# A change to a kernel

A Trainium2 kernel in Tile. Each change is traced through the code before it is run; then its result is given, and at the end why.

## The inputs

From the reference program:

~~~python
D_MODEL = 1024
BATCH = 1
SEQ = 2048
DEPTH = 1
GRID_W = 64
HEAD_DIM = 64
A_HEADS = D_MODEL // (2 * HEAD_DIM)
A_KV_HEADS = A_HEADS // 4
A_WINDOW = 128
A_BLOCK = 128
B_HEADS = D_MODEL // (2 * HEAD_DIM)
B_KH_MAX = 8
B_KW = 16
D_FF = 4 * D_MODEL
EPS = 1e-6
A_WIDTH = A_HEADS * HEAD_DIM
A_KV_WIDTH = A_KV_HEADS * HEAD_DIM
B_WIDTH = B_HEADS * HEAD_DIM
IN_WIDTH = A_WIDTH + 2 * A_KV_WIDTH + 3 * B_WIDTH + 2 * D_MODEL
kernel_name = "hybrid_window_gqa_natten_gated_encoder"
_drawn_inputs = setup_inputs
def setup_inputs(seed: int = 0) -> dict:
    key = jax.random.key(seed)
    ks = jax.random.split(key, 14)
    f32 = jnp.float32
    def nrm(k, shape, scale):
        return jax.random.normal(k, shape, f32) * scale
    return {
        "x": nrm(ks[0], (BATCH, SEQ, D_MODEL), 1.0),
        "norm_mix": 1.0 + nrm(ks[1], (DEPTH, D_MODEL), 0.02),
        "w_in": nrm(ks[2], (DEPTH, D_MODEL, IN_WIDTH), D_MODEL ** -0.5),
        "b_gate": nrm(ks[3], (DEPTH, 2 * D_MODEL), 0.01),
        "sink": nrm(ks[4], (DEPTH, A_HEADS), 0.5),
        "rpb": nrm(ks[5], (DEPTH, B_HEADS, 2 * B_KH_MAX - 1, 2 * B_KW - 1), 0.1),
        "w_proj_a": nrm(ks[6], (DEPTH, A_WIDTH, D_MODEL), A_WIDTH ** -0.5),
        "w_proj_b": nrm(ks[7], (DEPTH, B_WIDTH, D_MODEL), B_WIDTH ** -0.5),
        "w_out": nrm(ks[8], (DEPTH, D_MODEL, D_MODEL), D_MODEL ** -0.5),
        "norm_mlp": 1.0 + nrm(ks[9], (DEPTH, D_MODEL), 0.02),
        "w_up": nrm(ks[10], (DEPTH, D_MODEL, D_FF), D_MODEL ** -0.5),
        "w_down": nrm(ks[11], (DEPTH, D_FF, D_MODEL), D_FF ** -0.5),
        "norm_final": 1.0 + nrm(ks[12], (D_MODEL,), 0.02),
    }
def setup_inputs(seed=0):
    import zlib
    import numpy as np
    out = dict(_drawn_inputs(seed))
    spreads = {}
    factors = {'norm_mix': 8.0,
     'b_gate': 39.19,
     'sink': 8.0,
     'rpb': 6.998,
     'norm_mlp': 9.203,
     'norm_final': 8.252}
    for name, (base, spread) in spreads.items():
        noise = np.random.default_rng([zlib.crc32(name.encode()), seed]).standard_normal(out[name].shape)
        drawn = base * np.exp(spread * noise) if base else spread * noise
        out[name] = __import__('jax').numpy.asarray(drawn.astype(out[name].dtype))
    for name, factor in factors.items():
        out[name] = (out[name] * factor).astype(out[name].dtype)
    return out
~~~

## The kernel

This version passes the check below.

~~~python
from contextlib import ExitStack, nullcontext
import concourse.bass as bass
import concourse.tile as tile
from concourse import mybir
from concourse.masks import make_identity
from concourse._compat import with_exitstack
F32 = mybir.dt.float32
F32R = mybir.dt.float32r
AF = mybir.ActivationFunctionType
ALU = mybir.AluOpType
PSUM = bass.MemoryType.PSUM
DRAM = bass.MemoryType.DRAM
D = 1024
S = 2048
HD = 64
AH = 8
BH = 8
FF = 4096
EPS = 1e-6
P = 128
KC = D // P
NB = 4
BT = 512
ROWS = 32
GW = 64
NEG = -1.0e30
O_QA, O_KA, O_VA, O_QB, O_KB, O_VB, O_GA, O_GB = 0, 512, 640, 768, 1280, 1792, 2304, 3328
B_R0 = [0, 4, 12, 20]
B_NR = [12, 16, 16, 12]
B_C0 = [0, 8, 24, 40]
B_W = [24, 32, 32, 24]
B_USE = [(0, 1), (0, 2), (0, 2), (1, 2), (1, 2), (2, 2), (2, 2), (3, 1)]
T_ROWS = 26
T_RO = 12
T_COFF = [8, 8, 8, 15]
T_W = [24, 32, 32, 24]
JT = [0, 1, 1, 2]
IT = [0, 1, 1, 2]
def bias_layout():
    off, at = {}, 0
    start = []
    for j in (0, 1, 3):
        start.append(at)
        for i in (0, 1, 3):
            off[(JT[j], IT[i])] = at - start[-1]
            at += B_NR[i] * B_W[j]
        start.append(at)
    return off, start, at
def host_constants():
    import numpy as np
    q = np.arange(128)[:, None]
    k = np.arange(384)[None, :] - 128
    dist = np.abs(q - k)
    da = np.where(dist <= 128, -dist.astype(np.float32), np.float32(NEG)).astype(np.float32)
    off, start, total = bias_layout()
    mb = np.zeros((128, total), np.float32)
    at = 0
    for j in (0, 1, 3):
        for i in (0, 1, 3):
            r = 8 * i + np.arange(8)[::-1]
            c = 16 * j + np.arange(16)[::-1]
            kr = B_R0[i] + np.arange(B_NR[i])
            kc = B_C0[j] + np.arange(B_W[j])
            rs = np.clip(r - 4, 0, ROWS - 8)
            cs = np.clip(c - 8, 0, GW - 16)
            okr = (kr[None] >= rs[:, None]) & (kr[None] < rs[:, None] + 8)
            okc = (kc[None] >= cs[:, None]) & (kc[None] < cs[:, None] + 16)
            ok = okr[:, None, :, None] & okc[None, :, None, :]
            n = B_NR[i] * B_W[j]
            mb[:, at : at + n] = np.where(ok.reshape(128, n), np.float32(0), np.float32(NEG))
            at += n
    return da, mb
@with_exitstack
def encoder_layer(ctx, tc, x, norm_mix, w_in, b_gate, sink, rpb, w_pa, w_pb, w_out,
                  norm_mlp, w_up, w_down, norm_final, dist_a, mask_b, out):
    nc = tc.nc
    V, A, G, PE, SY = nc.vector, nc.scalar, nc.gpsimd, nc.tensor, nc.sync
    def pool(name, side=None, space=None, stack=None):
        kw = {"reuse_waits": "tile"} if space is not DRAM else {}
        if side:
            kw["side"] = side
        if space:
            kw["space"] = space
        return (stack or ctx).enter_context(tc.tile_pool(name=name, bufs=1, **kw))
    cp = pool("cp", side="left")
    wp = pool("wp", side="right")
    dp = pool("dp", space=DRAM)
    pp = pool("pp", space=PSUM)
    n_ps = [0]
    def psum(tag, bufs):
        n_ps[0] += 1
        return pp.tile([P, 512], F32, tag=tag, bufs=bufs, name=f"{tag}_{n_ps[0]}")
    n_t = [0]
    def T(pl, shape, dt, tag, bufs):
        n_t[0] += 1
        return pl.tile(shape, dt, tag=tag, bufs=bufs, name=f"{tag}_{n_t[0]}")
    ident = cp.tile([P, P], F32, name="ident")
    make_identity(nc, ident)
    g_mix = cp.tile([P, KC], F32, name="g_mix")
    g_mlp = cp.tile([P, KC], F32, name="g_mlp")
    bg = cp.tile([P, 16], F32, name="bg")
    sink_t = cp.tile([P, AH], F32, name="sink_t")
    power = cp.tile([P, 1], F32, name="power")
    G.memset(power, -0.5)
    warm = cp.tile([P, 1], F32, name="warm")
    G.memset(warm, 1.0)
    A.activation(warm, warm, AF.Square)
    def flipped(t):
        (step, n), _ = t.ap
        return bass.AP(t.tensor, t.offset + P - 1, [[step, n], [P, 4], [-16, 8], [-1, 16]])
    def bcast(ap1d, n):
        return bass.AP(ap1d.tensor, ap1d.offset, [[0, P], [1, n]])
    qs_a = [dp.tile([2, P, S], F32, name=f"qs_a{t}") for t in range(4)]
    qs_b = [dp.tile([2, P, S], F32, name=f"qs_b{t}") for t in range(4)]
    ks_a = dp.tile([2, P, S], F32, name="ks_a")
    ks_b = [dp.tile([2, P, S], F32, name=f"ks_b{t}") for t in range(4)]
    vs_a = dp.tile([S, 2, P], F32, name="vs_a")
    vs_b = dp.tile([S, BH, P], F32, name="vs_b")
    zg = [[dp.tile([2, D, BT], F32, name=f"zg{b}")] for b in range(NB)]
    y_a = [dp.tile([256, S], F32, name=f"y_a{g}") for g in range(2)]
    y_b = [dp.tile([P, S], F32, name=f"y_b{t}") for t in range(4)]
    x2d = [dp.tile([BT, D], F32, name=f"x2d{b}") for b in range(NB)]
    tabs = [dp.tile([BH, T_ROWS * w], F32, name=f"tab{n}") for n, w in enumerate((24, 32, 24))]
    pending = []
    def put(dst, src):
        pending.append((dst, src))
    def flush(keep=0):
        while len(pending) > keep:
            A.dma_start(*pending.pop(0))
    def split_weights(raw, hl):
        A.copy(hl[:, 0], raw)
        G.tensor_tensor(out=hl[:, 1], in0=raw, in1=hl[:, 0].bitcast(F32), op=ALU.subtract)
    def slice_of(parts, pl=wp):
        raw = T(wp, [P, KC, P], F32, "raw", 2)
        at = 0
        for ap, n in parts:
            SY.dma_start(raw[:, at : at + n, :], ap.rearrange("(k p) f -> p k f", p=P))
            at += n
        hl = T(pl, [P, 2, KC, P], F32R, "whl", 2 if pl is wp else 1)
        split_weights(raw, hl)
        return hl
    def cols(w, c, n=P):
        return w[:, c : c + n]
    def mm3(ps, lh, ll, rh, rl, first, last):
        PE.matmul(ps, lh, rh, start=first, stop=False)
        PE.matmul(ps, lh, rl, start=False, stop=False)
        PE.matmul(ps, ll, rh, start=False, stop=last)
    def feature_tile(ps, hl, pages):
        hi, lo = pages
        for k in range(KC):
            mm3(ps, hl[:, 0, k, :], hl[:, 1, k, :], hi[k // 4][:, k % 4, :], lo[k // 4][:, k % 4, :],
                k == 0, k == KC - 1)
    last_dma = [None]
    def load_tile(pl, tag, bufs, rows):
        t = T(pl, [P, D], F32, tag, bufs)
        last_dma[0] = SY.dma_start(t, rows).ins
        return t
    def rstd_of(pl, t):
        st = T(pl, [P, 4], F32, "st", 4)
        junk = T(pl, [P, 512], F32, "junk", 1)
        for n in range(2):
            A.activation(junk, t[:, n * 512 : (n + 1) * 512], AF.Square, accum_out=st[:, n : n + 1])
        r = st[:, 2 : 3]
        V.scalar_tensor_tensor(out=r, in0=st[:, 0:1], scalar=D * EPS, in1=st[:, 1:2], op0=ALU.add, op1=ALU.add)
        G.tensor_tensor(out=r, in0=r, in1=power, op=ALU.pow)
        return r
    def normalised(pl, tiles):
        for t in tiles:
            V.tensor_scalar(t, t, rstd_of(pl, t), float(D) ** 0.5, ALU.mult, ALU.mult)
    def transposed(tiles, gain, pages, banks):
        hi, lo = pages
        for k in range(KC):
            ps = psum(*banks[k % len(banks)])
            for t in range(4):
                PE.transpose(ps[:, t * P : (t + 1) * P], tiles[t][:, k * P : (k + 1) * P], ident)
            h, l = hi[k // 4][:, k % 4, :], lo[k // 4][:, k % 4, :]
            A.activation(h, ps, AF.Copy, scale=gain[:, k : k + 1])
            V.scalar_tensor_tensor(out=l, in0=ps, scalar=gain[:, k : k + 1], in1=h.bitcast(F32),
                                   op0=ALU.mult, op1=ALU.subtract)
    def pages_of(pl, tag, bufs):
        return ([T(pl, [P, 4, BT], F32R, tag, bufs) for _ in range(2)],
                [T(pl, [P, 4, BT], F32R, tag, bufs) for _ in range(2)])
    s_h1 = ExitStack()
    s_h0 = ExitStack()
    s_x = ExitStack()
    h1 = pool("h1", side="left", stack=s_h1)
    h0 = pool("h0", side="left", stack=s_h0)
    xp = pool("xp", side="left", stack=s_x)
    xf = x[0]
    hp = []
    def make_h(b):
        pg = pages_of(h1 if b else h0, "hT", 12 if b else 4)
        tiles = [load_tile(xp, "xin", 8, xf[b * BT + t * P : b * BT + (t + 1) * P]) for t in range(4)]
        if b == 0:
            with tc.issue_after(last_dma[0]), nc.allow_non_contiguous_dma(reason="small per-feature vectors"):
                SY.dma_start(g_mix, norm_mix[0].rearrange("(k p) -> p k", p=P))
                SY.dma_start(g_mlp, norm_mlp[0].rearrange("(k p) -> p k", p=P))
                SY.dma_start(bg, b_gate[0].rearrange("(k p) -> p k", p=P))
                SY.dma_start(sink_t, bcast(sink[0], AH))
        normalised(xp, tiles)
        transposed(tiles, g_mix, pg, (("pt", 2), ("s", 2), ("pt", 2), ("s", 2), ("av", 1)))
        hp.append(pg)
    def qk_tile(pl, col, dst, scale, tiled=False, whl=wp):
        hl = slice_of([(cols(w_in[0], col), KC)], whl)
        yield
        for b in range(NB):
            ps = psum("mm", 3)
            feature_tile(ps, hl, hp[b])
            th = T(wp, [P, BT], F32, "z", 2)
            tl = T(pl, [P, BT], F32, "el", 2)
            if tiled:
                pv = ps.rearrange("p (r j c) -> p j r c", r=8, j=4)
                hv, lv, hr, lr = (flipped(t) for t in (th, tl, th.bitcast(F32R), tl.bitcast(F32R)))
                A.copy(hr, pv)
                V.tensor_tensor(out=lr, in0=pv, in1=hv, op=ALU.subtract)
            else:
                A.activation(th.bitcast(F32R), ps, AF.Copy, scale=scale)
                V.scalar_tensor_tensor(out=tl.bitcast(F32R), in0=ps, scalar=scale, in1=th,
                                       op0=ALU.mult, op1=ALU.subtract)
            flush()
            for e in range(2):
                for z, t in enumerate((th, tl)):
                    put(dst[e, z * 64 : z * 64 + 64, b * BT : (b + 1) * BT], t[e * 64 : e * 64 + 64, :])
            yield
    def v_tile(pl, col, dst):
        hl = slice_of([(cols(w_in[0], col), KC)])
        yield
        for b in range(NB):
            ps = psum("mm", 3)
            feature_tile(ps, hl, hp[b])
            vt = T(wp, [P, BT], F32, "z", 2)
            A.copy(vt, ps)
            p2 = psum("mm", 3)
            for t in range(4):
                PE.transpose(p2[:, t * P : (t + 1) * P], vt[:, t * P : (t + 1) * P], ident)
            flush()
            v2 = T(pl, [P, 4, 2, 2, 64], F32, "v2", 1)
            p2v = p2.rearrange("p (t e d) -> p t e d", t=4, e=2)
            A.copy(v2[:, :, :, 0].bitcast(F32R), p2v)
            V.tensor_tensor(out=v2[:, :, :, 1].bitcast(F32R), in0=p2v, in1=v2[:, :, :, 0], op=ALU.subtract)
            put(dst[b * BT : (b + 1) * BT].rearrange("(t p) e d -> p t (e d)", p=P),
                v2.rearrange("p t e z d -> p t (e z d)"))
            yield
    make_h(0)
    first = [qk_tile(xp, O_KA, ks_a, 1.0), v_tile(xp, O_VA, vs_a), qk_tile(xp, O_QA, qs_a[0], 0.125, whl=xp)]
    for f in first:
        next(f)
    for b in range(NB):
        if b + 1 < NB:
            make_h(b + 1)
        for f in first:
            next(f, None)
    for f in first:
        next(f, None)
    flush()
    s_x.close()
    s_a = ExitStack()
    ap_ = pool("ap", side="left", stack=s_a)
    rp = rpb[0]
    for n, (w, lo_rel) in enumerate(((24, -8), (32, -8), (24, -15))):
        tb = T(ap_, [BH, T_ROWS, w], F32, "v2", 1)
        G.memset(tb, 0.0)
        ncol = min(w, 15 - lo_rel + 1)
        first = 15 + lo_rel
        SY.dma_start(tb[:, T_RO - 7 : T_RO + 8, 0:ncol], rp[:, :, first : first + ncol])
        SY.dma_start(tabs[n], tb.rearrange("h r w -> h (r w)"))
    dist = T(ap_, [P, 384], F32, "dist", 1)
    SY.dma_start(dist, dist_a)
    bias_a = [None] * 2
    def make_bias_a(g):
        t = T(ap_, [P, 4, 384], F32, "biasa", 1)
        for h in range(4):
            G.tensor_scalar(t[:, h], dist, 2.0 ** -(4 * g + h + 1), 1.0, ALU.mult, ALU.mult)
        bias_a[g] = t
    done = []
    def attn_a(g, i):
        c0, c1 = (1 if i == 0 else 0), (2 if i == 15 else 3)
        lo, hi = c0 * P, c1 * P
        n = hi - lo
        base = (i - 1) * P
        q = T(ap_, [P, 4, P], F32R, "qa", 2)
        for t in range(2):
            SY.dma_start(q[:, 2 * t : 2 * t + 2, :].bitcast(F32),
                         qs_a[2 * g + t][:, :, i * P : (i + 1) * P].rearrange("e p t -> p e t"))
        ka = T(ap_, [P, 2, 384], F32R, "ka", 2)
        SY.dma_start(ka[:, 0, lo:hi].bitcast(F32), ks_a[g, :, base + lo : base + hi])
        SY.dma_start(ka[0:64, 1, lo:hi].bitcast(F32), ks_a[g, 64:128, base + lo : base + hi])
        SY.dma_start(ka[64:128, 1, lo:hi].bitcast(F32), ks_a[g, 0:64, base + lo : base + hi])
        v = T(ap_, [P, 3, P], F32R, "va", 3)
        SY.dma_start(v[:, c0:c1, :].bitcast(F32),
                     vs_a[base + lo : base + hi, g, :].rearrange("(c p) d -> p c d", p=P))
        s = T(ap_, [P, 4, 384], F32, "sa", 3)
        st = T(ap_, [P, 5, 4], F32, "sta", 4)
        mx, nm, sm, es, ri = (st[:, k, :] for k in range(5))
        for h in range(4):
            ps = psum("s", 2)
            PE.matmul(ps[:, :n], q[:, h, :], ka[:, 0, lo:hi], start=True, stop=False)
            PE.matmul(ps[:, :n], q[:, h, :], ka[:, 1, lo:hi], start=False, stop=True)
            V.tensor_tensor_reduce(out=s[:, h, lo:hi], in0=ps[:, :n], in1=bias_a[g][:, h, lo:hi], scale=1.0,
                                   scalar=sink_t[:, 4 * g + h : 4 * g + h + 1], op0=ALU.add, op1=ALU.max,
                                   accum_out=mx[:, h : h + 1])
        V.tensor_scalar(nm, mx, -1.0, None, ALU.mult)
        V.tensor_tensor(out=es, in0=sink_t[:, 4 * g : 4 * g + 4], in1=nm, op=ALU.add)
        A.activation(es, es, AF.Exp)
        for h in range(4):
            A.activation(s[:, h, lo:hi], s[:, h, lo:hi], AF.Exp, bias=nm[:, h : h + 1], accum_out=sm[:, h : h + 1])
        V.tensor_tensor(out=sm, in0=sm, in1=es, op=ALU.add)
        V.reciprocal(ri, sm)
        for h in range(4):
            G.tensor_scalar(s[:, h, lo:hi], s[:, h, lo:hi], ri[:, h : h + 1], 1.0, ALU.mult, ALU.mult)
        yield
        po = psum("av", 1)
        for c in range(c0, c1):
            pt = psum("pt", 2)
            for h in range(4):
                PE.transpose(pt[:, h * P : (h + 1) * P], s[:, h, c * P : (c + 1) * P], ident)
            ph = T(ap_, [P, 512], F32R, "ph", 3)
            pl = T(ap_, [P, 512], F32R, "pl", 3)
            A.copy(ph, pt)
            V.tensor_tensor(out=pl, in0=pt, in1=ph.bitcast(F32), op=ALU.subtract)
            PE.matmul(po, v[:, c, :], ph, start=c == c0, stop=False)
            last = PE.matmul(po, v[:, c, :], pl, start=False, stop=c == c1 - 1).ins
        done.append(last)
        t = T(ap_, [64, 512], F32, "ya", 2)
        A.copy(t, po[64:128, :])
        V.tensor_tensor(out=t, in0=po[0:64, :], in1=t, op=ALU.add)
        flush()
        put(y_a[g].rearrange("(h d) t -> d h t", d=64)[:, :, i * P : (i + 1) * P],
            t.rearrange("d (h q) -> d h q", h=4))
    def chain(gens):
        now = None
        for g in gens:
            next(g)
            if now is not None:
                yield from now
            now = g
        yield from now
    def drive(units, ahead=1):
        live = []
        for u in units:
            next(u)
            live.append(u)
            if len(live) > ahead:
                next(live.pop(0), None)
        for u in live:
            next(u, None)
    def paced(filler, pieces, total, rest, lag):
        for n in pieces:
            at = n * 32 // (total - rest) - lag if n < total - rest else 31
            with tc.issue_after(done[at]) if at >= 0 else nullcontext():
                next(filler, None)
    def units_a(g):
        make_bias_a(g)
        for i in range(16):
            yield attn_a(g, i)
    for _ in chain([qk_tile(ap_, O_QA + P, qs_a[1], 0.125)]):
        pass
    flush()
    dense = [qk_tile(ap_, O_QA + 2 * P, qs_a[2], 0.125), qk_tile(ap_, O_QA + 3 * P, qs_a[3], 0.125)]
    for t in range(4):
        dense.append(qk_tile(ap_, O_QB + t * P, qs_b[t], 1.0, tiled=True))
        dense.append(qk_tile(ap_, O_KB + t * P, ks_b[t], 0.125))
    fill = chain(dense)
    drive(units_a(0))
    paced(fill, range(8), 40, 0, 3)
    flush()
    drive(units_a(1))
    last_a = done[-1]
    paced(fill, range(8, 40), 40, 0, 3)
    del done[:]
    flush()
    s_a.close()
    def gate_tile(f, blocks):
        hl = slice_of([(cols(w_in[0], O_GA + f * P), KC)])
        yield
        for b in blocks:
            ps = psum("mm", 3)
            feature_tile(ps, hl, hp[b])
            z = T(wp, [P, BT], F32, "z", 2)
            A.copy(z, ps)
            A.dma_start(zg[b][0][f // 8, (f % 8) * P : (f % 8 + 1) * P, :], z)
            yield
    gates_0 = chain(gate_tile(f, (0,)) for f in range(16))
    s_v = ExitStack()
    vp = pool("vp", side="left", stack=s_v)
    with tc.issue_after(last_a):
        for _ in range(4):
            next(gates_0)
    hl = T(vp, [P, 2, KC, BT], F32R, "whl", 1)
    for half in range(2):
        raw = T(vp, [P, 4, BT], F32, "raw", 2)
        SY.dma_start(raw, w_in[0][half * BT : half * BT + BT, O_VB : O_VB + BT].rearrange("(k p) f -> p k f", p=P))
        split_weights(raw, hl[:, :, 4 * half : 4 * half + 4])
    for tok in range(0, S, P):
        ps = psum("mm", 3)
        hi, lo = hp[tok // BT]
        at = slice(tok % BT, tok % BT + P)
        for k in range(KC):
            mm3(ps, hi[k // 4][:, k % 4, at], lo[k // 4][:, k % 4, at], hl[:, 0, k, :], hl[:, 1, k, :], k == 0, k == KC - 1)
        v2 = T(vp, [P, BH, 2, 64], F32, "v2", 2)
        pv = ps.rearrange("p (e d) -> p e d", e=BH)
        A.copy(v2[:, :, 0].bitcast(F32R), pv)
        V.tensor_tensor(out=v2[:, :, 1].bitcast(F32R), in0=pv, in1=v2[:, :, 0], op=ALU.subtract)
        flush()
        put(vs_b[tok : tok + P], v2.rearrange("p e z d -> p e (z d)"))
    flush()
    s_v.close()
    for _ in gates_0:
        pass
    s_h0.close()
    s_b = ExitStack()
    bp = pool("bp", side="left", stack=s_b)
    boff, bstart, btotal = bias_layout()
    masks = T(bp, [P, btotal], F32, "masks", 1)
    SY.dma_start(masks, mask_b)
    jstart = {0: bstart[0], 1: bstart[2], 2: bstart[4]}
    jlen = {0: bstart[1] - bstart[0], 1: bstart[3] - bstart[2], 2: bstart[5] - bstart[4]}
    def make_bias_b(h, jt):
        j = (0, 1, 3)[jt]
        w = B_W[j]
        t = T(bp, [P, 1280], F32, "biasb", 2)
        for i in (0, 1, 3):
            n = B_NR[i] * w
            o = boff[(jt, IT[i])]
            first = h * T_ROWS * w + (B_R0[i] - 8 * i - 7 + T_RO) * w + (B_C0[j] - 16 * j - 15 + T_COFF[j])
            src = bass.AP(tabs[jt].tensor, tabs[jt].offset + first, [[w, 8], [1, 16], [1, n]])
            SY.dma_start(t[:, o : o + n], src)
        G.tensor_tensor(out=t[:, : jlen[jt]], in0=t[:, : jlen[jt]],
                        in1=masks[:, jstart[jt] : jstart[jt] + jlen[jt]], op=ALU.add)
        return t
    def load_k(h):
        k = T(bp, [P, S], F32R, "kb", 2)
        SY.dma_start(k.bitcast(F32), ks_b[h // 2][h % 2])
        return k
    def attn_b(h, j, k, bias):
        e, t = h % 2, h // 2
        w, jt = B_W[j], JT[j]
        kp = 4 * w
        q = T(bp, [P, 2, 4, P], F32R, "qb", 3)
        qv = qs_b[t][e].rearrange("p (i j t) -> p i j t", i=4, j=4)[:, :, j, :]
        SY.dma_start(q[:, 0].bitcast(F32), qv)
        SY.dma_start(q[0:64, 1].bitcast(F32), qv[64:128])
        SY.dma_start(q[64:128, 1].bitcast(F32), qv[0:64])
        yield
        v = T(bp, [P, 8, P], F32R, "vb", 2)
        vsrc = vs_b.rearrange("(c r w) e d -> c r w e d", r=4, w=GW)
        for r in range(4):
            SY.dma_start(v[r * w : (r + 1) * w].bitcast(F32),
                         vsrc[:, r, B_C0[j] : B_C0[j] + w, h, :].rearrange("c w d -> w c d"))
        st = T(bp, [P, 4, 4], F32, "stb", 4)
        mx, nm, sm, ri = (st[:, n, :] for n in range(4))
        kv = k.rearrange("p (r c) -> p r c", c=GW)
        s = []
        for i in range(4):
            n = B_NR[i] * w
            ps = psum("s", 2)
            for z in range(2):
                PE.matmul(ps[:, :n], q[:, z, i, :], kv[:, B_R0[i] : B_R0[i] + B_NR[i], B_C0[j] : B_C0[j] + w],
                          start=z == 0, stop=z == 1)
            o = boff[(jt, IT[i])]
            si = T(bp, [P, 512], F32, "sb", 10)
            V.tensor_tensor_reduce(out=si[:, :n], in0=ps[:, :n], in1=bias[:, o : o + n], scale=1.0, scalar=-3.0e38,
                                   op0=ALU.add, op1=ALU.max, accum_out=mx[:, i : i + 1])
            s.append(si)
        V.tensor_scalar(nm, mx, -1.0, None, ALU.mult)
        for i in range(4):
            n = B_NR[i] * w
            A.activation(s[i][:, :n], s[i][:, :n], AF.Exp, bias=nm[:, i : i + 1], accum_out=sm[:, i : i + 1])
        V.reciprocal(ri, sm)
        for i in range(4):
            n = B_NR[i] * w
            G.tensor_scalar(s[i][:, :n], s[i][:, :n], ri[:, i : i + 1], 1.0, ALU.mult, ALU.mult)
        yield
        flush()
        po = psum("av", 1)
        first = True
        for pair in range(4):
            pt = psum("pt", 2)
            at, pieces = 0, []
            for c in (2 * pair, 2 * pair + 1):
                i0, ni = B_USE[c]
                for i in range(i0, i0 + ni):
                    rr = (4 * c - B_R0[i]) * w
                    PE.transpose(pt[:kp, at + (i - i0) * P : at + (i - i0 + 1) * P], s[i][:, rr : rr + kp], ident)
                pieces.append((c, i0, ni, at))
                at += ni * P
            ph = T(bp, [P, 512], F32R, "phb", 3)
            pl = T(bp, [P, 512], F32R, "plb", 3)
            A.copy(ph[:kp, :at], pt[:kp, :at])
            V.tensor_tensor(out=pl[:kp, :at], in0=pt[:kp, :at], in1=ph[:kp, :at].bitcast(F32), op=ALU.subtract)
            if pair == 0:
                pieces.reverse()
            for c, i0, ni, o in pieces:
                for z, src in enumerate((ph, pl)):
                    last = PE.matmul(po[:, i0 * P : (i0 + ni) * P], v[:kp, c, :],
                              src[:kp, o : o + ni * P], start=first, stop=(c == 7 and z == 1),
                              skip_group_check=True).ins
                    first = False
        done.append(last)
        y = T(bp, [64, BT], F32, "yb", 2)
        A.copy(y, po[64:128, :])
        V.tensor_tensor(out=y, in0=po[0:64, :], in1=y, op=ALU.add)
        put(y_b[t].rearrange("(e d) (i j t) -> e d i j t", e=2, i=4, j=4)[e, :, :, j, :],
            y.rearrange("d (i t) -> d i t", i=4))
    def all_b():
        for h in range(BH):
            k = load_k(h)
            for j in range(4):
                if j != 2:
                    bias = make_bias_b(h, JT[j])
                u = attn_b(h, j, k, bias)
                next(u)
                yield u
    def ahead_of(units, n):
        ready = []
        for u in units:
            ready.append(u)
            if len(ready) > n:
                yield ready.pop(0)
        yield from ready
    fill = chain(gate_tile(f, (1, 2, 3)) for f in range(16))
    drive(ahead_of(all_b(), 1))
    flush()
    s_b.close()
    pg_r = pool("pg_r", side="right")
    s_4 = ExitStack()
    p4 = pool("p4", side="right", stack=s_4)
    def load_y(b):
        yh, yl = [], []
        for n in range(2):
            h = T(pg_r, [P, 4, BT], F32R, "page", 4)
            l = T(pg_r, [P, 4, BT], F32R, "page", 4)
            for c in range(4):
                raw = T(p4, [P, BT], F32, "yraw", 2)
                src = (y_a[c // 2][(c % 2) * P : (c % 2 + 1) * P] if n == 0 else y_b[c])[:, b * BT : (b + 1) * BT]
                SY.dma_start(raw, src)
                hc, lc = h[:, c], l[:, c]
                if n == 1:
                    raw = flipped(raw)
                    hc, lc = (t.rearrange("p (r j c) -> p j r c", r=8, j=4) for t in (hc, lc))
                A.copy(hc, raw)
                V.tensor_tensor(out=lc, in0=raw, in1=hc.bitcast(F32), op=ALU.subtract)
            yh.append(h)
            yl.append(l)
        return yh, yl
    first_y = load_y(0)
    paced(fill, range(48), 48, 5, 4)
    s_h1.close()
    h2e = pool("h2e", side="left")
    s_wo = ExitStack()
    pwo = pool("pwo", side="left", stack=s_wo)
    wo = []
    def load_wo(n):
        rv = T(p4, [P, D], F32, "xr", 5)
        SY.dma_start(rv, w_out[0][n * P : (n + 1) * P, :])
        hl = T(pwo, [P, 2, D], F32R, "wo", 8)
        A.copy(hl[:, 0], rv)
        V.tensor_tensor(out=hl[:, 1], in0=rv, in1=hl[:, 0].bitcast(F32), op=ALU.subtract)
        wo.append(hl)
    def x2_tiles(pl, tag, bufs, b):
        return [load_tile(pl, tag, bufs, x2d[b][t * P : (t + 1) * P]) for t in range(4)]
    for b in range(NB):
        yh, yl = first_y if b == 0 else load_y(b)
        mh = T(p4, [P, KC, BT], F32R, "mh", 1)
        ml = T(p4, [P, KC, BT], F32R, "ml", 1)
        for f in range(8):
            hl = slice_of([(cols(w_pa[0], f * P), 4), (cols(w_pb[0], f * P), 4)])
            parts = []
            for n in range(2):
                ps = psum("mm" if n == 0 else "s", 3 if n == 0 else 2)
                for c in range(4):
                    mm3(ps, hl[:, 0, 4 * n + c, :], hl[:, 1, 4 * n + c, :], yh[n][:, c], yl[n][:, c], c == 0, c == 3)
                g = T(wp if n else p4, [P, BT], F32, "z", 2)
                SY.dma_start(g, zg[b][0][n, f * P : (f + 1) * P, :])
                A.activation(g, g, AF.Sigmoid, bias=bg[:, 8 * n + f : 8 * n + f + 1])
                V.tensor_tensor(out=g, in0=ps, in1=g, op=ALU.mult)
                parts.append(g)
            G.tensor_tensor(out=parts[0], in0=parts[0], in1=parts[1], op=ALU.add)
            A.copy(mh[:, f], parts[0])
            V.tensor_tensor(out=ml[:, f], in0=parts[0], in1=mh[:, f].bitcast(F32), op=ALU.subtract)
            if b == 0:
                load_wo(f)
        if b == NB - 1:
            tiles = x2_tiles(p4, "xr", 5, 1)
            normalised(p4, tiles)
            h2_second = pages_of(pg_r, "page", 4)
            transposed(tiles, g_mlp, h2_second, (("av", 1),))
        tiles = []
        for t in range(4):
            row0 = b * BT + t * P
            xt = load_tile(p4, "xr", 5, xf[row0 : row0 + P])
            for c in range(2):
                xc = xt[:, c * BT : (c + 1) * BT]
                ps = psum("pt", 2)
                for k in range(KC):
                    mm3(ps, mh[:, k, t * P : (t + 1) * P], ml[:, k, t * P : (t + 1) * P],
                        wo[k][:, 0, c * BT : (c + 1) * BT], wo[k][:, 1, c * BT : (c + 1) * BT], k == 0, k == KC - 1)
                V.tensor_tensor(out=xc, in0=ps, in1=xc, op=ALU.add)
            flush()
            put(x2d[b][t * P : (t + 1) * P], xt)
            tiles.append(xt)
        if b == 0:
            h2_first = pages_of(h2e, "h2e", 4)
            flush()
            normalised(p4, tiles)
            transposed(tiles, g_mlp, h2_first, (("av", 1),))
    flush()
    s_4.close()
    s_wo.close()
    mp = pool("mp", side="left")
    gf = mp.tile([P, D], F32, name="gf")
    SY.dma_start(gf, bcast(norm_final, D))
    G.tensor_scalar(gf, gf, float(D) ** 0.5, 1.0, ALU.mult, ALU.mult)
    def finish(m, acc):
        for t in range(8):
            r = rstd_of(mp, acc[t])
            row0 = (8 * m + t) * P
            for c in range(2):
                half = acc[t][:, c * BT : (c + 1) * BT]
                V.scalar_tensor_tensor(out=half, in0=half, scalar=r,
                                       in1=gf[:, c * BT : (c + 1) * BT], op0=ALU.mult, op1=ALU.mult)
                SY.dma_start(out[0, row0 : row0 + P, c * BT : (c + 1) * BT], half)
    GF = 2
    NG = FF // P // GF
    pages = [h2_first, h2_second]
    old = None
    for m in range(2):
        acc = []
        for grp in range(NG):
            last = grp == NG - 1
            ats, wds = [], []
            if last and m == 0:
                nxt = x2_tiles(mp, "xin", 8, 2)
                normalised(mp, nxt)
            for f in range(grp * GF, (grp + 1) * GF):
                hl = slice_of([(cols(w_up[0], f * P), KC)])
                raw = T(mp, [P, D], F32, "rawd", 2)
                SY.dma_start(raw, w_down[0][f * P : (f + 1) * P, :])
                wd = T(mp, [P, 2, D], F32R, "wd", 3)
                split_weights(raw, wd)
                at = T(mp, [P, 2, 2 * BT], F32R, "at", 3)
                for b in range(2):
                    ps = psum("mm", 3)
                    feature_tile(ps, hl, pages[b])
                    r = T(wp, [P, BT], F32, "z", 2)
                    A.activation(r, ps, AF.Relu)
                    V.tensor_tensor(out=r, in0=r, in1=r, op=ALU.mult)
                    A.copy(at[:, 0, b * BT : (b + 1) * BT], r)
                    G.tensor_tensor(out=at[:, 1, b * BT : (b + 1) * BT], in0=r,
                                    in1=at[:, 0, b * BT : (b + 1) * BT].bitcast(F32), op=ALU.subtract)
                ats.append(at)
                wds.append(wd)
            if grp == 0:
                if old is not None:
                    finish(0, old)
                acc = x2_tiles(mp, "acc", 8, 2 * m) + x2_tiles(mp, "acc", 8, 2 * m + 1)
            if last and m == 0:
                pages = []
                for b in (2, 3):
                    if b == 3:
                        nxt = x2_tiles(mp, "xin", 8, 3)
                        normalised(mp, nxt)
                    pages.append(pages_of(h2e, "h2e", 4) if b == 2 else pages_of(pg_r, "page", 4))
                    transposed(nxt, g_mlp, pages[-1], (("mm", 3),))
            for t in range(8):
                for c in range(2):
                    ps = psum("s" if c else "pt", 2)
                    for n in range(GF):
                        mm3(ps, ats[n][:, 0, t * P : (t + 1) * P], ats[n][:, 1, t * P : (t + 1) * P],
                            wds[n][:, 0, c * BT : (c + 1) * BT], wds[n][:, 1, c * BT : (c + 1) * BT],
                            n == 0, n == GF - 1)
                    half = acc[t][:, c * BT : (c + 1) * BT]
                    V.tensor_tensor(out=half, in0=ps, in1=half, op=ALU.add)
        old = acc
    finish(1, acc)
_INS = ["x", "norm_mix", "w_in", "b_gate", "sink", "rpb", "w_proj_a", "w_proj_b", "w_out",
        "norm_mlp", "w_up", "w_down", "norm_final"]
_OUTS = [((1, 2048, 1024), "float32")]
def kernel(**inputs):
    import numpy as _np
    import concourse.bacc as _bacc
    import concourse.tile as _tile
    from concourse import mybir as _mybir
    from concourse.bass_utils import run_bass_kernel_spmd as _run
    nc = _bacc.Bacc("TRN2", target_bir_lowering=False, num_devices=1, dynamic_dma_scratch_size=1024)
    arrays, args = {}, []
    named = [(n, _np.ascontiguousarray(inputs[n])) for n in _INS]
    named += list(zip(("dist_a", "mask_b"), host_constants()))
    for name, a in named:
        arrays[f"in_{name}_dram"] = a
        args.append(nc.dram_tensor(f"in_{name}_dram", a.shape, _mybir.dt.from_np(a.dtype), kind="ExternalInput").ap())
    for i, (shape, dtype) in enumerate(_OUTS):
        dt = _mybir.dt.from_np(_np.dtype(dtype))
        args.append(nc.dram_tensor(f"out_{i}_dram", shape, dt, kind="ExternalOutput").ap())
    with _tile.TileContext(nc, schedule_with_timeline_sim=True) as tc:
        encoder_layer(tc, *args)
    r = _run(nc, [arrays], core_ids=[0])
    got = tuple(r.results[0][f"out_{i}_dram"] for i in range(len(_OUTS)))
    return got[0]
~~~

## The check

Each version is built for the chip and then run in the instruction-level simulator with its race detector on. The run must end, and the outputs must be finite and agree with the reference within bounds. A version can fail by a data race, a semaphore race, a deadlock, NaN or inf, wrong values, a read of memory that it has not written, or a refusal by the build. The simulator fills memory that was never written with NaN and refuses most reads of bytes that still belong to an earlier tile. Tile gives a tile its slot at its first write; tiles of one tag take their slots in the order in which the code first writes them, while other ready work may be reordered; a deadlock over slots is found when the kernel is built.

## Change 1, to the kernel above

~~~diff
--- before.py
+++ after.py
@@ -83,9 +83,11 @@
             kw["space"] = space
         return (stack or ctx).enter_context(tc.tile_pool(name=name, bufs=1, **kw))
     cp = pool("cp", side="left")
-    wp = pool("wp", side="right")
+    s_w = ExitStack()
+    wp = pool("wp", side="right", stack=s_w)
     dp = pool("dp", space=DRAM)
-    pp = pool("pp", space=PSUM)
+    s_pp = ExitStack()
+    pp = pool("pp", space=PSUM, stack=s_pp)
     n_ps = [0]
     def psum(tag, bufs):
         n_ps[0] += 1
@@ -522,7 +524,8 @@
     drive(ahead_of(all_b(), 1))
     flush()
     s_b.close()
-    pg_r = pool("pg_r", side="right")
+    s_pg = ExitStack()
+    pg_r = pool("pg_r", side="right", stack=s_pg)
     s_4 = ExitStack()
     p4 = pool("p4", side="right", stack=s_4)
     def load_y(b):
@@ -546,7 +549,7 @@
     first_y = load_y(0)
     paced(fill, range(48), 48, 5, 4)
     s_h1.close()
-    h2e = pool("h2e", side="left")
+    h2d = [dp.tile([D, BT], F32, name=f"h2d{b}") for b in range(NB)]
     s_wo = ExitStack()
     pwo = pool("pwo", side="left", stack=s_wo)
     wo = []
@@ -580,11 +583,6 @@
             V.tensor_tensor(out=ml[:, f], in0=parts[0], in1=mh[:, f].bitcast(F32), op=ALU.subtract)
             if b == 0:
                 load_wo(f)
-        if b == NB - 1:
-            tiles = x2_tiles(p4, "xr", 5, 1)
-            normalised(p4, tiles)
-            h2_second = pages_of(pg_r, "page", 4)
-            transposed(tiles, g_mlp, h2_second, (("av", 1),))
         tiles = []
         for t in range(4):
             row0 = b * BT + t * P
@@ -599,80 +597,273 @@
             flush()
             put(x2d[b][t * P : (t + 1) * P], xt)
             tiles.append(xt)
-        if b == 0:
-            h2_first = pages_of(h2e, "h2e", 4)
-            flush()
-            normalised(p4, tiles)
-            transposed(tiles, g_mlp, h2_first, (("av", 1),))
+        flush()
+        normalised(p4, tiles)
+        for k in range(KC):
+            ps = psum("av", 1)
+            for t in range(4):
+                PE.transpose(ps[:, t * P : (t + 1) * P], tiles[t][:, k * P : (k + 1) * P], ident)
+            ht = T(pwo, [P, BT], F32, "h2s", 3)
+            A.activation(ht, ps, AF.Copy, scale=g_mlp[:, k : k + 1])
+            put(h2d[b][k * P : (k + 1) * P, :], ht)
+            flush(1)
     flush()
     s_4.close()
+    s_pg.close()
+    s_w.close()
     s_wo.close()
-    mp = pool("mp", side="left")
-    gf = mp.tile([P, D], F32, name="gf")
+    s_pp.close()
+    pm = pool("pm", space=PSUM)
+    def bank():
+        n_ps[0] += 1
+        return pm.tile([P, 512], F32, tag="b", bufs=8, name=f"b_{n_ps[0]}")
+    def add(eng, out, a, b, op=ALU.add):
+        eng.tensor_tensor(out=out, in0=a, in1=b, op=op)
+    def split(src, hi, lo, eng):
+        A.copy(hi, src)
+        eng.tensor_tensor(out=lo, in0=src, in1=hi.bitcast(F32), op=ALU.subtract)
+    def mm3s(ps, lh, ll, rh, rl, first, last):
+        PE.matmul(ps, lh, rh, start=first, stop=False, skip_group_check=True)
+        PE.matmul(ps, lh, rl, start=False, stop=False, skip_group_check=True)
+        PE.matmul(ps, ll, rh, start=False, stop=last, skip_group_check=True)
+    def halves(t):
+        return t[:, 0:2], t[:, 2:4]
+    ats = [None] + [[dp.tile([P, 2, BT], F32, name=f"at{n}_{k}") for k in range(16)] for n in range(1, 8)]
+    s_up = ExitStack()
+    up_ = pool("up", side="right", stack=s_up)
+    def rawpage():
+        return T(up_, [P, 4, BT], F32, "raw", 5)
+    def up_weights(q):
+        ws = []
+        for p in range(2):
+            w = rawpage()
+            SY.dma_start(w, w_up[0][p * BT : (p + 1) * BT, q * BT : (q + 1) * BT].rearrange("(k p) f -> p k f", p=P))
+            ws.append(w)
+        return ws
+    def up_left(ws):
+        a11, a21 = ws[0][:, :, 0:256], ws[0][:, :, 256:512]
+        a12, a22 = ws[1][:, :, 0:256], ws[1][:, :, 256:512]
+        out = {}
+        def parts(src, eng):
+            hl = T(up_, [P, 2, 4, 256], F32R, "whl", 4)
+            split(src, hl[:, 0], hl[:, 1], eng)
+            return hl
+        out[1] = parts(a11, V)
+        s1 = T(up_, [P, 4, 256], F32, "S", 2)
+        add(V, s1, a21, a22)
+        out[5] = parts(s1, V)
+        add(V, a21, a11, a21, ALU.subtract)
+        s2 = T(up_, [P, 4, 256], F32, "S", 2)
+        add(V, s2, a22, a21, ALU.subtract)
+        out[6] = parts(s2, V)
+        out[2] = parts(a12, V)
+        out[7] = parts(a21, V)
+        out[4] = parts(a22, G)
+        add(V, a12, a12, s2, ALU.subtract)
+        out[3] = parts(a12, G)
+        return out
+    def up_right(m):
+        right = {}
+        b = [[None, None], [None, None]]
+        for j, p in ((0, 0), (1, 0), (1, 1), (0, 1)):
+            b[p][j] = rawpage()
+            SY.dma_start(b[p][j], h2d[2 * m + j][p * BT : (p + 1) * BT, :].rearrange("(k p) t -> p k t", p=P))
+        b11, b12, b21, b22 = b[0][0], b[0][1], b[1][0], b[1][1]
+        def parts(n, src):
+            hi = T(up_, [P, 4, BT], F32R, "bh", 14)
+            lo = T(up_, [P, 4, BT], F32R, "bh", 14)
+            for s, h, l in zip(halves(src), halves(hi), halves(lo)):
+                split(s, h, l, V)
+            right[n] = (hi, lo)
+        def adds(out, a, c, op):
+            for o, x, y in zip(halves(out), halves(a), halves(c)):
+                add(V, o, x, y, op)
+        parts(1, b11)
+        t1 = rawpage()
+        adds(t1, b12, b11, ALU.subtract)
+        parts(5, t1)
+        adds(b12, b22, b12, ALU.subtract)
+        adds(b11, b12, b11, ALU.add)
+        parts(6, b11)
+        parts(2, b21)
+        parts(7, b12)
+        adds(b21, b21, b11, ALU.subtract)
+        parts(4, b21)
+        parts(3, b22)
+        return right
+    def up_tmp():
+        return T(up_, [P, BT], F32, "c", 11)
+    def squared(c, src=None):
+        A.activation(c, c if src is None else src, AF.Relu)
+        A.activation(c, c, AF.Square)
+    def up_quad(m, q, lf, right):
+        x, y, z = [None] * 2, [None] * 2, [None] * 2
+        c1, u2, c11, c22 = [None] * 2, [None] * 2, [None] * 2, [None] * 2
+        def keep(n, a, c):
+            SY.dma_start(ats[n][2 * q + a][:, m], c)
+        for n in (1, 5, 6, 2, 7, 4, 3):
+            hl, (rh, rl) = lf[n], right[n]
+            for a in range(2):
+                if n == 1:
+                    x[a] = bank()
+                elif n == 5:
+                    z[a] = bank()
+                elif n == 6:
+                    y[a] = bank()
+                ps = {1: x, 2: x, 5: z, 3: z, 6: y, 7: y, 4: y}[n][a]
+                at = slice(a * P, (a + 1) * P)
+                for k in range(4):
+                    mm3s(ps, hl[:, 0, k, at], hl[:, 1, k, at], rh[:, k], rl[:, k], k == 0 and n in (1, 5, 6), k == 3)
+                if n == 1:
+                    c1[a] = up_tmp()
+                    A.copy(c1[a], ps)
+                elif n == 6:
+                    u2[a] = up_tmp()
+                    add(V, u2[a], ps, c1[a])
+                elif n == 2:
+                    c11[a] = up_tmp()
+                    squared(c11[a], ps)
+                    keep(1, a, c11[a])
+                elif n == 7:
+                    c22[a] = up_tmp()
+                    add(V, c22[a], ps, c1[a])
+                    add(V, c22[a], z[a], c22[a])
+                    squared(c22[a])
+                    keep(4, a, c22[a])
+                elif n == 4:
+                    add(V, c1[a], ps, c1[a])
+                    squared(c1[a])
+                    keep(2, a, c1[a])
+                elif n == 3:
+                    a11, a12, a21, a22 = c11[a], c1[a], u2[a], c22[a]
+                    add(V, a21, ps, a21)
+                    squared(a21)
+                    s1, s2, s4 = up_tmp(), up_tmp(), up_tmp()
+                    add(V, s1, a21, a22)
+                    keep(5, a, s1)
+                    add(V, a21, a11, a21, ALU.subtract)
+                    keep(7, a, a21)
+                    add(V, s2, s1, a11, ALU.subtract)
+                    keep(6, a, s2)
+                    add(V, s4, a12, s2, ALU.subtract)
+                    keep(3, a, s4)
+    for m in range(2):
+        right = up_right(m)
+        if m == 0:
+            ws = up_weights(0)
+        for q in range(8):
+            lf = up_left(ws)
+            if q < 7 or m == 0:
+                ws = up_weights((q + 1) % 8)
+            up_quad(m, q, lf, right)
+    s_up.close()
+    dq = pool("dq", side="right")
+    def left(n, k, part=None):
+        raw = T(dq, [P, 2, BT], F32, "da", 4)
+        hl = T(dq, [P, 2, 2, BT], F32R, "dah", 4)
+        use = slice(0, 2) if part is None else slice(part, part + 1)
+        SY.dma_start(raw[:, use], ats[n][k][:, use])
+        split(raw[:, use], hl[:, 0, use], hl[:, 1, use], V)
+        return hl
+    def w_block(k, p, j):
+        f = 4 * (k // 2) + 2 * p + k % 2
+        w = T(dq, [P, BT], F32, "dw", 8)
+        SY.dma_start(w, w_down[0][f * P : (f + 1) * P, j * BT : (j + 1) * BT])
+        return w
+    t2 = [None] * 16
+    def right_raw(n, k):
+        if n == 1:
+            b11 = w_block(k, 0, 0)
+            b12, b22 = w_block(k, 0, 1), w_block(k, 1, 1)
+            t2[k] = T(dq, [P, BT], F32, "t2", 16)
+            add(V, b12, b22, b12, ALU.subtract)
+            add(V, t2[k], b12, b11)
+            return b11
+        if n == 6:
+            return t2[k]
+        w = w_block(k, *{2: (1, 0), 7: (0, 0), 5: (1, 1), 3: (1, 1), 4: (1, 0)}[n])
+        if n == 7:
+            add(V, w, t2[k], w, ALU.subtract)
+        elif n in (5, 4):
+            add(V, w, w, t2[k], ALU.subtract)
+        return w
+    def right_(n, k):
+        hl = T(dq, [P, 2, BT], F32R, "dwh", 4)
+        split(right_raw(n, k), hl[:, 0], hl[:, 1], V)
+        return hl
+    def row_of(i, t):
+        return (t // 4) * 1024 + i * BT + (t % 4) * P
+    def add_x2(c, i, j, t):
+        r = row_of(i, t)
+        xt = T(dq, [P, BT], F32, "x2", 3)
+        SY.dma_start(xt, x2d[r // BT][r % BT : r % BT + P, j * BT : (j + 1) * BT])
+        add(V, c, c, xt)
+    gf = T(dq, [P, D], F32, "gf", 1)
     SY.dma_start(gf, bcast(norm_final, D))
     G.tensor_scalar(gf, gf, float(D) ** 0.5, 1.0, ALU.mult, ALU.mult)
-    def finish(m, acc):
-        for t in range(8):
-            r = rstd_of(mp, acc[t])
-            row0 = (8 * m + t) * P
-            for c in range(2):
-                half = acc[t][:, c * BT : (c + 1) * BT]
-                V.scalar_tensor_tensor(out=half, in0=half, scalar=r,
-                                       in1=gf[:, c * BT : (c + 1) * BT], op0=ALU.mult, op1=ALU.mult)
-                SY.dma_start(out[0, row0 : row0 + P, c * BT : (c + 1) * BT], half)
-    GF = 2
-    NG = FF // P // GF
-    pages = [h2_first, h2_second]
-    old = None
-    for m in range(2):
-        acc = []
-        for grp in range(NG):
-            last = grp == NG - 1
-            ats, wds = [], []
-            if last and m == 0:
-                nxt = x2_tiles(mp, "xin", 8, 2)
-                normalised(mp, nxt)
-            for f in range(grp * GF, (grp + 1) * GF):
-                hl = slice_of([(cols(w_up[0], f * P), KC)])
-                raw = T(mp, [P, D], F32, "rawd", 2)
-                SY.dma_start(raw, w_down[0][f * P : (f + 1) * P, :])
-                wd = T(mp, [P, 2, D], F32R, "wd", 3)
-                split_weights(raw, wd)
-                at = T(mp, [P, 2, 2 * BT], F32R, "at", 3)
-                for b in range(2):
-                    ps = psum("mm", 3)
-                    feature_tile(ps, hl, pages[b])
-                    r = T(wp, [P, BT], F32, "z", 2)
-                    A.activation(r, ps, AF.Relu)
-                    V.tensor_tensor(out=r, in0=r, in1=r, op=ALU.mult)
-                    A.copy(at[:, 0, b * BT : (b + 1) * BT], r)
-                    G.tensor_tensor(out=at[:, 1, b * BT : (b + 1) * BT], in0=r,
-                                    in1=at[:, 0, b * BT : (b + 1) * BT].bitcast(F32), op=ALU.subtract)
-                ats.append(at)
-                wds.append(wd)
-            if grp == 0:
-                if old is not None:
-                    finish(0, old)
-                acc = x2_tiles(mp, "acc", 8, 2 * m) + x2_tiles(mp, "acc", 8, 2 * m + 1)
-            if last and m == 0:
-                pages = []
-                for b in (2, 3):
-                    if b == 3:
-                        nxt = x2_tiles(mp, "xin", 8, 3)
-                        normalised(mp, nxt)
-                    pages.append(pages_of(h2e, "h2e", 4) if b == 2 else pages_of(pg_r, "page", 4))
-                    transposed(nxt, g_mlp, pages[-1], (("mm", 3),))
-            for t in range(8):
-                for c in range(2):
-                    ps = psum("s" if c else "pt", 2)
-                    for n in range(GF):
-                        mm3(ps, ats[n][:, 0, t * P : (t + 1) * P], ats[n][:, 1, t * P : (t + 1) * P],
-                            wds[n][:, 0, c * BT : (c + 1) * BT], wds[n][:, 1, c * BT : (c + 1) * BT],
-                            n == 0, n == GF - 1)
-                    half = acc[t][:, c * BT : (c + 1) * BT]
-                    V.tensor_tensor(out=half, in0=ps, in1=half, op=ALU.add)
-        old = acc
-    finish(1, acc)
+    sums = {}
+    def squares(c, i, j, t):
+        if (i, t) not in sums:
+            sums[i, t] = T(dq, [P, 4], F32, "st", 16)
+        junk = T(dq, [P, BT], F32, "junk", 2)
+        A.activation(junk, c, AF.Square, accum_out=sums[i, t][:, j : j + 1])
+    def finish(c, i, t):
+        st = sums[i, t]
+        r = st[:, 2 : 3]
+        V.scalar_tensor_tensor(out=r, in0=st[:, 0:1], scalar=D * EPS, in1=st[:, 1:2], op0=ALU.add, op1=ALU.add)
+        G.tensor_tensor(out=r, in0=r, in1=power, op=ALU.pow)
+        o = out[0, row_of(i, t) : row_of(i, t) + P]
+        late, early = 1 - i, i
+        V.scalar_tensor_tensor(out=c[late], in0=c[late], scalar=r, in1=gf[:, late * BT : (late + 1) * BT],
+                               op0=ALU.mult, op1=ALU.mult)
+        A.activation(c[early], c[early], AF.Copy, scale=r)
+        for j in range(2):
+            SY.dma_start(o[:, j * BT : (j + 1) * BT], c[j])
+    def early(c, i, t):
+        j = i
+        add_x2(c, i, j, t)
+        squares(c, i, j, t)
+        G.tensor_tensor(out=c, in0=c, in1=gf[:, j * BT : (j + 1) * BT], op=ALU.mult)
+    X, Y, Z, W = ([T(dq, [P, BT], F32, tag, 8) for _ in range(8)] for tag in "XYZW")
+    for n in (1, 6, 2, 7, 5, 3, 4):
+        for group in ((range(8),) if n != 4 else (range(4), range(4, 8))):
+            part = None if n != 4 else group[0] // 4
+            banks = {t: bank() for t in group}
+            for k in range(16):
+                lf, rt = left(n, k, part), right_(n, k)
+                for t in group:
+                    at = slice((t % 4) * P, (t % 4 + 1) * P)
+                    mm3s(banks[t], lf[:, 0, t // 4, at], lf[:, 1, t // 4, at], rt[:, 0], rt[:, 1], k == 0, k == 15)
+            for t in group:
+                ps = banks[t]
+                if n == 1:
+                    A.copy(X[t], ps)
+                elif n == 6:
+                    add(V, Y[t], ps, X[t])
+                elif n == 2:
+                    add(V, X[t], ps, X[t])
+                elif n == 7:
+                    add(V, Z[t], ps, Y[t])
+                elif n == 5:
+                    p5 = T(dq, [P, BT], F32, "p5", 3)
+                    A.copy(p5, ps)
+                    add(V, W[t], ps, Z[t])
+                    add(V, Y[t], p5, Y[t])
+                elif n == 3:
+                    add(V, Y[t], ps, Y[t])
+                    squares(Y[t], 0, 1, t)
+                    finish((X[t], Y[t]), 0, t)
+                else:
+                    add(V, Z[t], ps, Z[t])
+                    squares(Z[t], 1, 0, t)
+                    finish((Z[t], W[t]), 1, t)
+            for t in group:
+                if n == 2:
+                    early(X[t], 0, t)
+                elif n == 5:
+                    add_x2(Y[t], 0, 1, t)
+                    add_x2(Z[t], 1, 0, t)
+                    early(W[t], 1, t)
 _INS = ["x", "norm_mix", "w_in", "b_gate", "sink", "rpb", "w_proj_a", "w_proj_b", "w_out",
         "norm_mlp", "w_up", "w_down", "norm_final"]
 _OUTS = [((1, 2048, 1024), "float32")]
~~~

### Trace

1. Hunks, in order.
   - Pools: `wp` and `pp` get their own stacks `s_w` and `s_pp`. `pg_r` gets `s_pg`.
   - `h2e` is removed. DRAM tiles `h2d[b]` of [1024, 512] replace it.
   - Output-projection loop: the block for `h2_second` goes. Every block b now normalises, transposes in bank `av`, scales into `h2s` (3 bufs in `pwo`) and stores to `h2d[b]`.
   - Closings: `s_4`, `s_pg`, `s_w`, `s_wo`, `s_pp`, then `pm` with 8 banks under tag `b`.
   - Up-projection: seven products per 2x2 block split. Pool `up` has `raw` 5, `whl` 4, `S` 2, `bh` 14, `c` 11. Results go to DRAM `ats`.
   - Down-projection: the same scheme in pool `dq`, with SBUF sums X, Y, Z, W.

2. Pool order. On the right side `wp`, `pg_r`, `p4` are opened, and they close as `p4`, `pg_r`, `wp`. On the left `pwo` closes above `cp`. PSUM tags mm 3, s 2, pt 2, av 1 make 8 banks, and `s_pp.close()` comes before `pm` asks for 8. All are nested, so this closes.

3. Space. In `up`: raw 5 x 8 = 40 KiB, whl 4 x 8 = 32, S 2 x 4 = 8, bh 14 x 8 = 112, c 11 x 2 = 22, total 214 KiB. Constants add under 2 KiB. The scratch is set by `dynamic_dma_scratch_size=1024`, so the limit is near 223 KiB of the 224 active per partition that the Trainium skill's SBUF page gives. The gap is over 5 KiB. `dq`: 16 + 32 + 16 + 32 + 16 + 4 + 6 + 4 + 6 + 64 = 196 KiB plus small tiles. It fits.

4. `h2d` writers. `put(h2d[b][k * P : (k + 1) * P, :], ht)` runs for k 0..7 and b 0..3, with `flush(1)` leaving one pending. The next flush, or the final `flush()` before the closings, sends it. Each row is written before `up_right` loads it. Three `h2s` slots with at most one pending store leave free slots.

5. Up algebra. With A the transposed weight, `out[5]` is A21+A22, `a21` becomes S3 = A11-A21, `s2 = a22 - a21` is S2, and `a12 - s2` is S4. On the right, `t1` = B12-B11, `b12` becomes B22-B12, `b11` becomes T2, and `b21` becomes B21-T2, that is -T4.
   Sums: x = P1+P2 gives C11. z = P5, y = P6+P7, and `c22` = y+P1+P5 gives C22. y then adds -P4, so `c1` is C21. z adds P3, and with `u2` = P1+P6 this gives C12. Correct.

6. Accumulation bits. `start` is true only for n in (1, 5, 6) at k == 0, and each is the first write to its own bank tile. The Trainium skill's PSUM page says a later matmul without `first_mm` adds where bits are set. VectorE reads between do not change the bits. x, y and z sit in separate banks, so no start clears another group.

7. Tag `c`: the quad makes c1 x2, u2 x2, c11 x2, c22 x2, then s1, s2, s4 for a = 0, which is 11. For a = 1 three more are needed. By then the four tiles of a = 0 have had their last read or store, and s1, s2, s4 of a = 0 follow. A freed slot suffices.

8. Tag `raw`, 5 slots, m = 0. `up_right(0)` takes b11, b12, b22, b21, t1: exactly 5. All end with right factors. `up_weights(0)` then takes two as they free. During q = 0..7, two pages are consumed while two are loaded, so 4 slots are enough. This part closes.

9. Tag `raw` at the turn from m = 0 to m = 1. The line `if q < 7 or m == 0: ws = up_weights((q + 1) % 8)` runs at m = 0, q = 7, and writes two pages ws[0], ws[1] for the next m. Then `right = up_right(m)` runs before `lf = up_left(ws)`. First writes in one tag follow the code, so ws holds 2 slots, b11, b12, b22 take the other 3, and b21 finds none.
   Question: can any of these five be released before b21 and t1 are written? b11 is last read in `adds(b21, b21, b11, ALU.subtract)`, b12 in `parts(7, b12)`, b22 in `parts(3, b22)`. All three come after the use of t1 (`b12` is overwritten only once t1 has read it). So only ws can give slots, through `up_left` running ahead.

10. Running `up_left` ahead of the rest of `up_right`. It reads only ws pages, so it may be ready. It makes seven `whl` tiles in the order 1, 5, 6, 2, 7, 4, 3 with 4 slots.
   - Tiles 1, 5, 6, 2 fill the slots, once the quad of m = 0, q = 7 has ended.
   - Tile 7 needs lf[1] released. The n = 1 matmuls need `right[1]`, split from b11, which is loaded. `bh` slots free after the last quad of m = 0. So lf[1] can be released and tile 7 written.
   - ws[0] holds a11 and a21, whose last read is that split of `a21`. Its page frees and b21 takes it.

11. One page is still short: t1. Occupied are b11, b12, b22, b21, ws[1]. ws[1] holds a12 and a22 and is released only after `parts(a22, G)` and `parts(a12, G)`, tiles 4 and 3 of `whl`. The four `whl` slots hold 5, 6, 2, 7. Releasing 5 needs the n = 5 matmuls, which read `right[5]`, split from t1. Releasing 6 needs T2, built from b12 after t1 has read it. Releasing 2 needs `right[2]`, whose `bh` tiles come after those of `right[5]` in their tag; 7 likewise.
   The cycle: t1 waits for ws[1]; ws[1] for `whl` tile 4; tile 4 for lf[5]; lf[5] for `right[5]`; `right[5]` for t1. Reordering was already allowed its best case in step 10 and does not break it.

12. Is a count wrong? `rawpage` is `T(up_, [P, 4, BT], F32, "raw", 5)` and t1 comes from `rawpage()`, so the tag is shared. Seven pages (2 + 4 + 1) are demanded from five, with one obtainable early. The condition is true for m == 0 at q = 7. The cycle stands.

13. Down part, briefly. `w_block` gives f = 4q + 2p + a for k = 2q + a, matching what `keep` stores. The signs for n = 7, 5, 4 give T3, T1, -T4. X, Y, Z, W end as C11, C12, C21, C22. `dw` with 8 slots needs three at a time. For n = 4 only the loaded `part` is read. No fault found there.

14. Weighing. Algebra, accumulation bits, space and DRAM names hold. The single fault is the slot cycle over `raw` and `whl` at the start of m = 1. It follows from tag order, the slot counts and the data dependencies, on every schedule, and would be met when the kernel is built. The forecast is a deadlock.

Verdict before the run: it deadlocks (chance of passing: 5 in 100).

### Result

The version deadlocked.

~~~text
DeadlockException: Deadlock detected!
Tile whl_1806_15779 (needed by I-15780, InstTensorCopy from kernel.py::623) is waiting for a slot of tag 'whl' of pool 'up' (bufs=4); all of that tag's slots are held by whl_1801_15764, whl_1803_15770, whl_1804_15773, whl_1805_15776.
Tile raw_1786_15714 (needed by I-15715, InstTensorTensor from kernel.py::621) is waiting for a slot of tag 'raw' of pool 'up' (bufs=5); all of that tag's slots are held by raw_1765_15460, raw_1780_15700, raw_1781_15702, raw_1782_15704, raw_1783_15706.
If the tiles on a line above must be live at the same time, raise bufs= for their tag or give some of them another tag.
  line 886, in kernel: with _tile.TileContext(nc, schedule_with_timeline_sim=True) as tc:
~~~

## Trying a fix

Step 11 found this cycle: `raw_1786_15714` is t1, with `raw_1765_15460` (ws[1]) and the four b pages holding all five slots. `whl_1806_15779` is tile 4, blocked by tiles 5, 6, 2, 7. Weight pages must be requested after t1.

~~~diff
--- before.py
+++ after.py
@@ -750,10 +750,9 @@
     for m in range(2):
         right = up_right(m)
-        if m == 0:
-            ws = up_weights(0)
+        ws = up_weights(0)
         for q in range(8):
             lf = up_left(ws)
-            if q < 7 or m == 0:
-                ws = up_weights((q + 1) % 8)
+            if q < 7:
+                ws = up_weights(q + 1)
             up_quad(m, q, lf, right)
     s_up.close()
~~~

At m = 1 the two pages of q = 7 free first, so b11, b12, b22, b21 and t1 fill the five `raw` slots; ws follows as they retire, the order that m = 0 already used. The 14 `bh` tiles free with the last quad. No slot count or space total changes. The remaining risk is the down part: its tags, 196 KiB and signs recount cleanly, so a pass is likely. Chance of passing: 84 in 100.

The patched version passed the check.

The run confirms that taking the weight pages after `up_right(m)` removes the deadlock, and that the down part builds and agrees in the simulator (the patched version was not run on a chip). It cures the fault, giving up the weight prefetch across the turn between halves. "Weight pages must be requested after t1" is too strong: the message also offers more slots or another tag, where there is room for another 8 KiB page.

## Why change 1 failed

The deciding rule comes from the stated check: tiles of one tag are first written in the order in which the code writes them. A prefetch over the turn between halves therefore stands ahead of all that `up_right` writes under the tag `raw`. Before the change, weight pages used `raw` and `rawd`, while activation pages used `h2e` and `page`, so a weight prefetch could not take a slot from the activations.

On a chip. The build stops while the instructions are being ordered, so no program exists and nothing reaches a chip.

The trace in hindsight. Step 11 decided it, with steps 9 and 10 counting the pages; the message bears out its prediction. The result also settles step 10's open point: the scheduler did run `up_left` ahead and free one page, and that was not enough. The patched version keeps the rest of the change, so the conclusions of steps 2 to 8 and 13 on space, bank starts, `h2d` writers and signs agree with a passing run in the simulator.

To carry over. When a prefetch crosses the end of an outer loop, add its tiles to those of the same tag that the next iteration's setup writes before consuming it. Then check whether running the consumer ahead can release enough slots, or itself stops on a second tag that needs the setup.
